# A change to a kernel

A Trainium2 kernel in raw Bass. Each change is traced through the code before it is run; then its result is given, and at the end why.

## The inputs

From the reference program:

~~~python
D_MODEL = 1024
BATCH = 1
SEQ = 1024
DEPTH = 1
CTX_LEN = 256
GRID_W = 64
DN_HEADS = 4
DN_DK = 128
DN_DV = 128
SSM_HEADS = 8
SSM_P = 64
SSM_N = 128
SSM_G = 2
CHUNK = 64
CONV_K = 3
N_EXPERTS = 16
EC_CAPACITY_FACTOR = 2
D_EXPERT = 512
EPS = 1e-6
DN_QK = DN_HEADS * DN_DK
DN_VW = DN_HEADS * DN_DV
SSM_DI = SSM_HEADS * SSM_P
SSM_BC = SSM_G * SSM_N
D_MIX = DN_VW + SSM_DI
CONV_SPLITS = (DN_QK, DN_QK, DN_VW, SSM_DI, SSM_BC, SSM_BC)
CONV_CH = sum(CONV_SPLITS)
REST_SPLITS = (DN_VW, SSM_DI, 2 * DN_HEADS, 2 * DN_HEADS, 2 * SSM_HEADS)
D_IN_PROJ = CONV_CH + sum(REST_SPLITS)
kernel_name = "hybrid_dit_deltanet_ssd_ecmoe"
_drawn_inputs = setup_inputs
def setup_inputs(seed: int = 0) -> dict:
    key = jax.random.key(seed)
    ks = jax.random.split(key, 24)
    f32 = jnp.float32
    def nrm(k, shape, scale):
        return jax.random.normal(k, shape, f32) * scale
    def a_log(k, shape):
        return jnp.log(jax.random.uniform(k, shape, f32, 1.0, 16.0))
    def dt_bias(k, shape):
        dt = jnp.exp(jax.random.uniform(k, shape, f32, float(np.log(1e-3)), float(np.log(1e-1))))
        return dt + jnp.log(-jnp.expm1(-dt))
    return {
        "x": nrm(ks[0], (BATCH, SEQ, D_MODEL), 1.0),
        "c": nrm(ks[1], (BATCH, D_MODEL), 1.0),
        "ctx": nrm(ks[2], (BATCH, CTX_LEN, D_MODEL), 1.0),
        "c_ctx": nrm(ks[3], (D_MODEL,), 1.0),
        "ada_w": nrm(ks[4], (DEPTH, D_MODEL, 6 * D_MODEL), 0.3 * D_MODEL ** -0.5),
        "ada_b": nrm(ks[5], (DEPTH, 6 * D_MODEL), 0.02),
        "norm_g": 1.0 + nrm(ks[6], (DEPTH, 4, D_MODEL), 0.1),
        "w_in": nrm(ks[7], (DEPTH, D_MODEL, D_IN_PROJ), D_MODEL ** -0.5),
        "conv_w": nrm(ks[8], (DEPTH, CONV_CH, CONV_K, CONV_K), 1.0 / CONV_K),
        "conv_b": nrm(ks[9], (DEPTH, CONV_CH), 0.02),
        "dn_A_log": a_log(ks[10], (DEPTH, 2, DN_HEADS)),
        "dn_dt_bias": dt_bias(ks[11], (DEPTH, 2, DN_HEADS)),
        "dn_norm_g": 1.0 + nrm(ks[12], (DEPTH, DN_DV), 0.1),
        "ssm_A_log": a_log(ks[13], (DEPTH, 2, SSM_HEADS)),
        "ssm_dt_bias": dt_bias(ks[14], (DEPTH, 2, SSM_HEADS)),
        "ssm_D": 1.0 + nrm(ks[15], (DEPTH, SSM_HEADS), 0.1),
        "ssm_norm_g": 1.0 + nrm(ks[16], (DEPTH, SSM_DI), 0.1),
        "w_out": nrm(ks[17], (DEPTH, D_MIX, D_MODEL), D_MIX ** -0.5),
        "router_w": nrm(ks[18], (DEPTH, D_MODEL, N_EXPERTS), D_MODEL ** -0.5),
        "exp_w_gate": nrm(ks[19], (DEPTH, N_EXPERTS, D_MODEL, D_EXPERT), D_MODEL ** -0.5),
        "exp_w_up": nrm(ks[20], (DEPTH, N_EXPERTS, D_MODEL, D_EXPERT), D_MODEL ** -0.5),
        "exp_w_down": nrm(ks[21], (DEPTH, N_EXPERTS, D_EXPERT, D_MODEL), D_EXPERT ** -0.5),
    }
def setup_inputs(seed=0):
    import zlib
    import numpy as np
    out = dict(_drawn_inputs(seed))
    spreads = {}
    factors = {'ctx': 31.077,
     'c_ctx': 33.638,
     'conv_b': 3.783,
     'dn_A_log': 3.173,
     'dn_norm_g': 3.249,
     'ssm_D': 30.134,
     'ssm_A_log': 3.371,
     'ssm_dt_bias': 2.968,
     'ssm_norm_g': 3.802}
    for name, (base, spread) in spreads.items():
        noise = np.random.default_rng([zlib.crc32(name.encode()), seed]).standard_normal(out[name].shape)
        drawn = base * np.exp(spread * noise) if base else spread * noise
        out[name] = jnp.asarray(drawn.astype(out[name].dtype))
    for name, factor in factors.items():
        out[name] = (out[name] * factor).astype(out[name].dtype)
    return out
~~~

## The kernel

This version passes the check below. Parts that the changes do not touch are left out, as marked.

~~~python
from contextlib import ExitStack
import concourse.bass as bass
from concourse import mybir
P = 128
F32 = mybir.dt.float32
U32 = mybir.dt.uint32
ALU = mybir.AluOpType
ACT = mybir.ActivationFunctionType
AX = mybir.AxisListType
EPS = 1e-6
NEG = -1.0e30
def hybrid_block(nc, x, c, ctx, c_ctx, ada_w, ada_b, norm_g, w_in, conv_w, conv_b, dn_A_log, dn_dt_bias,
                 dn_norm_g, ssm_A_log, ssm_dt_bias, ssm_D, ssm_norm_g, w_out, router_w,
                 exp_w_gate, exp_w_up, exp_w_down, out):
    T, D = x.shape[1:]
    TC = ctx.shape[1]
    DN_H, DK, SSM_H, SSM_P, SSM_G, GW = 4, 128, 8, 64, 2, 64
    KD = D // P
    NL, NC = T // P, TC // P
# ... lines 20 to 24 left out
    GR = T // GW
# ... lines 26 to 53 left out
    with ExitStack() as es:
# ... lines 55 to 57 left out
        def sem(name):
            if name not in sems:
                sems[name] = es.enter_context(nc.semaphore(name))
            return sems[name]
        ident = sb("ident", [P, P])
        ones = sb("ones", [P, P])
# ... lines 64 to 70 left out
        silu_c = sb("silu_c", [P, KD, 2])
# ... lines 72 to 88 left out
        AREA = 49664
        arena = sb("arena", [P, AREA])
        at = [0]
        vrows = arena[0:NV, 24000:24000 + P]
        srow = arena[0:1, 24200:24256]
        def take(n):
            at[0] += n
            assert at[0] <= AREA, at[0]
            return arena[:, at[0] - n:at[0]]
# ... lines 98 to 101 left out
        VT0 = at[0]
        vtok = take(NT * QK).rearrange("p (t n) -> p t n", t=NT)
        XT0 = at[0]
# ... lines 105 to 107 left out
        xall = arena[:, 0:NT * D].rearrange("p (t n) -> p t n", t=NT)
        hT = take(KD * TA).rearrange("p (k t) -> p k t", k=KD)
        ABLK = 4096
        aring = [arena[:, 11000 + i * ABLK:11000 + (i + 1) * ABLK].rearrange("p (k n) -> p k n", k=KD)
                 for i in range(3)]
        NW = 4
        wring = [take(KD * P).rearrange("p (k n) -> p k n", k=KD) for _ in range(NW)]
        GP = (GR + 2) * (GW + 2)
        CIN0 = at[0]
        cin_l = [take(GP).rearrange("p (r c) -> p r c", c=GW + 2) for _ in range(2)]
        cin_c = [take(TC + 2) for _ in range(2)]
        mrow = arena[0:2, at[0]:at[0] + 2 * D]
        cacc = [take(TA) for _ in range(2)]
        ctmp = take(TA)
        STG0 = at[0]
        stage = [take(QK) for _ in range(2)]
        g32, b32 = (take(3 * BL).rearrange("p (d n) -> p d n", d=3) for _ in range(2))
        zero = arena[:, 49152:49152 + 512]
# ... lines 126 to 134 stand in the diff
        kst = [arena[:, XT0 + i * NT * P:XT0 + (i + 1) * NT * P].rearrange("p (t n) -> p t n", t=NT) for i in range(2)]
        def square(ap):
# ... lines 137 to 148 stand in the diff
        ps = [es.enter_context(nc.psum_tensor(f"ps{i}", [P, 512], F32)) for i in range(8)]
        x_t = x.rearrange("a (t p) d -> (a t) p d", p=P)
        ctx_t = ctx.rearrange("a (t p) d -> (a t) p d", p=P)
        ada_k = ada_w.rearrange("a (k p) n -> (a p) k n", p=P)
        w_k = w_in.rearrange("a (k p) n -> (a p) k n", p=P)
        rw_k = router_w.rearrange("a (k p) n -> (a p) k n", p=P)
        taps_k = conv_w.rearrange("a (m p) i j -> (a p) m (i j)", p=P)
        NAB = 2 * D // 512
        tiles = []
        for i in range(DN_H):
            tiles.append((OFF_K + i * P, "k", i, True))
        for i in range(SSM_G):
            tiles.append((OFF_B + i * P, "B", i, True))
        for i in range(DN_H):
            tiles.append((OFF_Q + i * P, "q", i, False))
        for i in range(SSM_G):
            tiles.append((OFF_C + i * P, "C", i, False))
        for i in range(QK // P):
            tiles.append((OFF_Z + i * P, "zd", i, False))
        for i in range(DI // P - 1):
            tiles.append((OFF_Z + QK + i * P, "zs", i, False))
        for i in range(QK // P):
            tiles.append((OFF_V + i * P, "v", i, True))
        for i in range(DI // P):
            tiles.append((OFF_X + i * P, "x", i, True))
        tiles.append((OFF_Z + QK + DI - P, "zs", DI // P - 1, False))
        NM = len(tiles)
        def is_conv(m):
            return tiles[m][1] not in ("zd", "zs")
        def n_conv(m):
            return sum(is_conv(j) for j in range(m))
# ... lines 180 to 183 left out
        def n_kq(m):
            return sum(tl[1] in "kq" for tl in tiles[:m])
        M_K3, M_Q3, M_Z0, M_V0 = 3, 9, 12, 19
        XG = [(0, 4), (4, 4), (8, 2)]
        assert NL == 8 and NC == 2
        def parts_of(m):
            return [(0, 512), (512, 512)] + ([(1024, TC)] if tiles[m][3] else [])
        jobs = [[] for _ in range(NM + 1)]
        jobs[1] += [("grow", 0, 0), ("grow", 1, 0)]
        for m in range(1, NM + 1):
            kind, i = tiles[m - 1][1:3]
            if kind in ("k", "q"):
                jobs[m] += [("norm", m - 1, part) for part in range(len(parts_of(m - 1)))]
            elif kind in ("v", "x", "B"):
                jobs[m] += [("tok", m - 1, part) for part in range(len(XG))]
            elif kind == "zs":
                jobs[m] += [("ztok", m - 1, part) for part in range(2)]
        for i in range(DN_H):
            jobs[i + 3] += [("ktok", i, part) for part in range(len(XG))]
        for t in range(NT):
            jobs[M_K3 + 3 + t // 2] += [("kk", t, 0)]
        for t in range(NL):
# ... lines 206 to 213 stand in the diff
                AUX[job] = len(AUX)
        N_AUX = len(AUX)
        hflat = arena[:, W0:W0 + NT * D]
        beta_f = beta[:].rearrange("p t d h -> p t (d h)")
        def heads(ap, h=DN_H):
            return ap.rearrange("p (h n) -> p h n", h=h)
        def flat(ap):
# ... lines 221 to 229 left out
        E, AT, Xd, Yd, W, Y, Q, kgT, qgT, QE, ktail, R, U, S = ([] for _ in range(14))
        E8, xdt, xw, hs, ost, XY = ([] for _ in range(6))
# ... lines 232 to 279 left out
        def pe_scan(pe):
            mm = nc.tensor.matmul
            def per_head(out, lhsT, rhs):
                for h in range(DN_H):
                    last = mm(out[:, h * P:(h + 1) * P], lhsT[:, h, :], rhs[:, h, :], start=True, stop=True)
# ... lines 285 to 323 left out
            def outputs(step):
# ... lines 325 to 330 left out
                for h in range(DN_H):
                    o = bC[d][:, h * P:(h + 1) * P]
                    mm(o, qgT[d][:, h, :], S[d][:, h, :], start=True, stop=False)
                    last = mm(o, QE[d][:, h, :], U[d][:, h, :], start=False, stop=True)
# ... lines 335 to 340 left out
            def from_state(step):
# ... lines 342 to 345 left out
                for g in range(SSM_G):
                    last = mm(D_[:, g * 256:(g + 1) * 256], CT[:, g, cols(t)],
                              flat(hs[d][:, g * HPG:(g + 1) * HPG, :]), start=True, stop=True)
                last.then_inc(sem("s_fs"), 1)
            def from_chunk(step):
# ... lines 351 to 354 left out
                for h in range(SSM_H):
                    last = mm(D_[:, h * SSM_P:(h + 1) * SSM_P], E8[d][:, h, :], xdt[d][:, h, :],
                              start=True, stop=True)
                last.then_inc(sem("s_fc"), 1)
            def to_state(step):
# ... lines 360 to 363 left out
                for g in range(SSM_G):
                    last = mm(D_[:, g * 256:(g + 1) * 256], Btok[:, t, g * P:(g + 1) * P],
# ... lines 366 to 446 left out
        def dve_scan(dve, link):
# ... lines 448 to 468 left out
            def block_y(step):
                d, n = step
                dve.wait_ge(sem("s_blk"), part(4, step, 4))
                v.tensor_tensor(Y[d], Y[d], heads(bA[d][:]), ALU.add).then_inc(sem("s_py"), 1)
# ... lines 473 to 476 left out
            def new_s(step):
# ... lines 478 to 482 left out
                else:
                    for h in range(DN_H):
                        last = v.scalar_tensor_tensor(S[d][:, h, :], S[d][:, h, :], eGt[:, t, d, h:h + 1],
                                                      bB[d][:, h * P:(h + 1) * P], ALU.mult, ALU.add)
                last.then_inc(sem("s_s"), 1)
            def new_hs(step):
# ... lines 489 to 493 left out
                else:
                    dve.wait_ge(sem("s_hg"), turn(d, n))
                    last = v.tensor_tensor(flat(hs[d]), flat(hs[d]), D_[:], ALU.add)
# ... lines 497 to 504 left out
            def y_diag(step):
# ... lines 506 to 508 left out
                v.tensor_tensor(ost[d][:, QK:QK + DI], ost[d][:, QK:QK + DI], d_bank("ydiag", step)[:], ALU.add)\
# ... lines 510 to 666 left out
        fb = [take(D) for _ in range(2)]
        bb = [take(D) for _ in range(2)]
        zb_ = [take(DI) for _ in range(2)]
        zt_ = [take(QK).rearrange("p (h n) -> p h n", h=DN_H) for _ in range(2)]
        xr = [take(D) for _ in range(2)]
        mixT = [take(D).rearrange("p (k n) -> p k n", k=KD) for _ in range(2)]
        h2 = [take(D) for _ in range(2)]
        h2T = [take(D).rearrange("p (k n) -> p k n", k=KD) for _ in range(2)]
        rowv = take(3 * D).rearrange("p (r n) -> p r n", r=3)
        assert at[0] <= XT0
# ... lines 677 to 692 left out
        sq, rs, sm = ([take(8) for _ in range(2)] for _ in range(3))
# ... lines 694 to 696 left out
        for _ in range(2):
# ... lines 698 to 702 left out
        xs = [take(D) for _ in range(NX)]
        xsT = [take(D).rearrange("p (k n) -> p k n", k=KD) for _ in range(2)]
        hid = [take(F) for _ in range(2)]
        hidT = [take(F).rearrange("p (k n) -> p k n", k=KF) for _ in range(2)]
        ye = [take(D) for _ in range(2)]
        assert at[0] <= W0 + KD * D
        gu_bank = (2, 6)
        yt = arena[:, 0:NL * D].rearrange("p (t n) -> p t n", t=NL)
# ... lines 711 to 717 left out
        ORD = [NL // 2 - 1 - t // 2 if t % 2 == 0 else NL // 2 + t // 2 for t in range(NL)]
        def scan_over(eng):
            eng.wait_ge(sem("y_zero"), 32 * NL)
            for d in range(2):
                eng.wait_ge(sem(f"st_o{d}"), 16 * NL)
        def sp_tail(sp_):
# ... lines 724 to 752 left out
            def load_in(e):
                s = e % 2
                for j, src in enumerate((wg_e, wu_e)):
# ... lines 756 to 763 left out
            for e in range(E_N):
                if e == 0:
                    sp_.wait_ge(sem("logit"), NL)
                    sp_.wait_ge(sem("y_zero"), 32 * NL)
# ... lines 768 to 778 left out
        def pe_tail(pe):
            mm, tr = nc.tensor.matmul, nc.tensor.transpose
# ... lines 781 to 799 left out
            def router(t):
# ... lines 801 to 804 left out
                for k in range(KD):
                    last = mm(ps[1][:, 0:E_N], h2T[s][:, k, :], rw[:, k, :], start=(k == 0), stop=(k == KD - 1))
                last.then_inc(sem("logit"), 1)
            for t in range(NL):
# ... lines 809 to 821 left out
                for h in range(2):
                    if t == 0:
                        pe.wait_ge(sem(f"wo_in{h}"), 16)
                    for k in range(KD):
                        last = mm(ps[2 + 2 * s + h][:], mixT[s][:, k, :], wo[:, k, h * 512:(h + 1) * 512],
# ... lines 827 to 838 left out
            for r, src in enumerate((topv, topf, topvr, topfr)):
# ... lines 840 to 850 left out
            def gate_up(e, j):
# ... lines 852 to 857 left out
                for k in range(KD):
                    last = mm(ps[gu_bank[s] + j][:], xsT[s][:, k, :], ew[s][j][:, k, :], start=(k == 0), stop=(k == KD - 1))
# ... lines 860 to 867 left out
            def down(e):
# ... lines 869 to 873 left out
                for h in range(2):
                    for k in range(KF):
                        last = mm(ps[4 + h][:], hidT[s][:, k, :], ew[s][2][:, k, h * 512:(h + 1) * 512],
# ... lines 877 to 982 left out
        def dve_tail(dve, link):
# ... lines 984 to 987 left out
            link(v.tensor_tensor(m[:, 2 * KD:6 * KD], m[:, 2 * KD:6 * KD], vcols[:, V_AB + 2 * KD:V_NG], ALU.add))
            v.tensor_tensor(rcol[:, 0, :], m[:, 2 * KD:3 * KD], g[:, 1, :], ALU.mult)
            v.scalar_tensor_tensor(rcol[:, 1, :], m[:, 4 * KD:5 * KD], 1.0, g[:, 2, :], ALU.add, ALU.mult)
            v.tensor_copy(rcol[:, 2, :], m[:, 3 * KD:4 * KD])
            v.tensor_tensor(rcol[:, 3, :], m[:, 5 * KD:6 * KD], g[:, 3, :], ALU.mult).then_inc(sem("rcol"), 1)
            def front(t):
                s = t % 2
                dve.wait_ge(sem(f"m_in{s}"), 64 * (t // 2 + 1))
                link(v.tensor_tensor(fb[s], fb[s], bb[s], ALU.add))
# ... lines 997 to 999 left out
                link(v.tensor_tensor(fb[s][:, QK:D], fb[s][:, QK:D], bb[s][:, QK:D], ALU.add))
# ... lines 1001 to 1015 left out
            def back_sum(t):
                s = t % 2
                dve.wait_ge(sem("bsq"), 5 * t + 2)
                v.tensor_tensor(sm[s][:, 2:3], sm[s][:, 0:1], sm[s][:, 1:2], ALU.add).then_inc(sem("msum"), 1)
            def back_x2(t):
# ... lines 1021 to 1023 left out
                for h in range(2):
                    hs_ = slice(h * 512, (h + 1) * 512)
                    ins = v.scalar_tensor_tensor(x2[:, ORD[t], hs_], ps[2 + 2 * s + h][:], sm[s][:, 2:3], rowv[:, 0, hs_],
                                                 ALU.mult, ALU.mult)
                link(ins)
                dve.wait_ge(sem(f"xr_in{s}"), 16 * (t // 2 + 1))
                v.tensor_tensor(x2[:, ORD[t], :], x2[:, ORD[t], :], xr[s], ALU.add).then_inc(sem("x2"), 1)
            def back_h2(t):
# ... lines 1032 to 1038 left out
                v.tensor_tensor(h2[s], h2[s], rowv[:, 2, :], ALU.add).then_inc(sem("h2"), 1)
# ... lines 1040 to 1083 left out
            link(v.scalar_tensor_tensor(pick[:, 1], pick[:, 1], float(TH), ib, ALU.add, ALU.add))
# ... lines 1085 to 1100 left out
            for t in range(NL):
# ... lines 1102 to 1104 left out
                v.tensor_tensor(yt[:, t, :], yt[:, t, :], x2[:, t, :], ALU.add).then_inc(sem("fin"), 1)
        def pool_tail(pool):
# ... lines 1107 to 1114 left out
            pool.wait_ge(sem("y_zero"), 32 * NL)
# ... lines 1116 to 1121 left out
            for e in range(E_N):
# ... lines 1123 to 1128 left out
                p.indirect_dma_start(y_dram, bass.IndirectOffsetOnAxis(ap=idxT[:, e:e + 1], axis=0), ye[e % 2], None,
                                     compute_op=ALU.add).then_inc(sem("y_sc"), 16)
# ... lines 1131 to 1144 left out
        def staged(job):
            n = [0, 0]
            for k, j in enumerate([j for m in range(NM + 1) for j in jobs[m] if j[0] in ("kk", "qk")]):
# ... lines 1148 to 1152 left out
        def tile_cols(m, n):
            i = tiles[m][2]
            return slice(i * n, (i + 1) * n)
        @block.sync
        def _(sp_):
# ... lines 1158 to 1161 left out
                    .then_inc(sem(f"ada_in{b % 3}"), 16)
            for b in range(3, NAB):
                sp_.wait_ge(sem("ada_used"), b - 2)
                sp_.dma_start(aring[b % 3], ada_k[:, :, b * 512:(b + 1) * 512])\
                    .then_inc(sem(f"ada_in{b % 3}"), 16)
            for t in range(NT):
                src = x_t[t] if t < NL else ctx_t[t - NL]
                sp_.dma_start(xall[:, t, :], src).then_inc(sem(f"tile_in{t // 2}"), 16)
# ... lines 1170 to 1176 stand in the diff
                    .then_inc(sem(f"ada_in{b % 2 + 1}"), 16)
            def batch_loads():
                for i in range(2):
                    sp_.wait_ge(sem(f"stg_out{i}"), 16 * (1 + NB) * NT // 2)
                sp_.wait_ge(sem("g_out"), 80)
                bd = bd_dram.rearrange("w (d r) (b i) -> w d (r b) i", d=2, i=BL)
                R0 = NL * DN_H * NB
                sp_.wait_ge(sem("nrm_mul"), 2 * DN_H)
                for d, pp in enumerate((CTX0, CTX1)):
                    for dst, w in ((g32, 1), (b32, 0)):
                        sp_.dma_start(dst[:, d], bd[w, d, 0:R0]).then_inc(sem("bin"), 16)
                        sp_.dma_start(dst[pp, 2], bd[w, d, R0:]).then_inc(sem("bin"), 16)
                    sp_.dma_start(kbc_f[pp], kb_dram[NL:NT].rearrange("t h b f -> (t h b) f")).then_inc(sem("bin"), 16)
                sp_.dma_start(kb_f, kb_dram[0:NL].rearrange("t h b f -> (t h b) f")).then_inc(sem("bin"), 16)
            def batch_out():
                sp_.wait_ge(sem("blk_dve"), 3)
                for d, pp in enumerate((CTX0, CTX1)):
                    x_lat, x_ctx = (z_f[:, 0], z_f[pp, 2]) if d == 0 else (x1_f, xc1_f[pp])
# ... lines 1195 to 1206 stand in the diff
                        sp_.wait_ge(sem("aux_used"), AUX[(kind, i, part)] + 1)
                        for k, dst in enumerate((g_dram, eg_dram)):
                            for half in range(2):
                                sp_.dma_start(dst[half * 120:(half + 1) * 120], gst[:, (2 * k + half) * P:(2 * k + half + 1) * P])\
                                    .then_inc(sem("g_out"), 16)
                    elif kind == "grow":
                        sp_.wait_ge(sem("aux_used"), AUX[(kind, i, part)] + 1)
                        sp_.dma_start(bd_dram.rearrange("w r p -> r w p"), bst.rearrange("r (w p) -> r w p", w=2))\
                            .then_inc(sem("g_out"), 16)
                    elif kind == "ktok" and part == len(XG) - 1:
                        sp_.wait_ge(sem("aux_used"), AUX[(kind, i, part)] + 1)
                        sp_.dma_start(kt_dram[:, :, cols(i)].rearrange("t p c -> p t c"), kst[i % 2])\
                            .then_inc(sem(f"kst_out{i % 2}"), 16)
                    elif kind == "kk":
                        sp_.wait_ge(sem("aux_used"), AUX[(kind, i, part)] + 1)
                        st = staged((kind, i, part))[0]
                        sp_.dma_start(kk_dram[i], stage[st]).then_inc(sem(f"stg_out{st}"), 16)
                        for b in range(NB):
                            rows = slice(BL * b, BL * (b + 1))
                            sp_.dma_start(kb_dram[i, :, b].rearrange("h (j i) -> j h i", i=BL),
# ... lines 1227 to 1241 stand in the diff
            sp_.wait_ge(sem("ztok_out"), 16 * DI // P)
            sp_scan(sp_)
            sp_tail(sp_)
        def arrived(eng, m):
            s = (m + 1) % NW
            eng.wait_ge(sem(f"w_in{s}"), 16 * ((m + 1) // NW + 1))
        @block.gpsimd
        def _(pool):
            p = nc.gpsimd
            chain = [0]
            def link(ins):
                chain[0] += 1
                ins.then_inc(sem("pool_chain"), 1)
                pool.wait_ge(sem("pool_chain"), chain[0])
            p.memset(ident[:], 0.0).then_inc(sem("c1"), 1)
            p.memset(ones[:], 1.0).then_inc(sem("c1"), 1)
# ... lines 1258 to 1270 left out
            for m in range(NM):
                kind, i, has_ctx = tiles[m][1:]
# ... lines 1273 to 1276 left out
                    p.tensor_tensor(dst, dst, ctmp[:, 0:TA if has_ctx else T], ALU.mult)\
                        .then_inc(sem("nrm_mul"), 1)
                if m == 0:
                    y_zero_t = y_dram.rearrange("(t p) d -> t p d", p=P)
                    pool.wait_ge(sem("zero"), 1)
                    for t in range(NL):
                        for h in range(2):
                            pool.dma_start(y_zero_t[t, :, h * 512:(h + 1) * 512], zero).then_inc(sem("y_zero"), 16)
# ... lines 1285 to 1290 stand in the diff
                                 channel_multiplier=0))
            p.affine_select(out=kbc[CTX1], in_=kbc[CTX1], compare_op=ALU.is_ge, fill=0.0, base=-1, pattern=lower,
                            channel_multiplier=0).then_inc(sem("blk_pool"), 1)
            pool.wait_ge(sem("w_used"), NM + 1)
            pool.wait_ge(sem("aux_used"), N_AUX)
            pool.wait_ge(sem("xy_out"), 128)
            pool_scan(pool)
            pool_tail(pool)
        @block.tensor
        def _(pe):
            mm, tr = nc.tensor.matmul, nc.tensor.transpose
# ... lines 1302 to 1304 left out
            nc.tensor.matmul(ps[1][:, 0:56], ones[0:1, :], srow[0:1, :], start=True, stop=True)\
                .then_inc(sem("vT"), 1)
            pe.wait_ge(sem("silu_c"), 2)
            for b in range(NAB):
# ... lines 1309 to 1311 left out
                for k in range(KD):
                    last = nc.tensor.matmul(ps[2 + b % 2][0:2, :], silu_c[:, k, :], aring[b % 3][:, k, :],
                                            start=(k == 0), stop=(k == KD - 1))
                last.then_inc(sem("ada_used"), 1)
            pe.wait_ge(sem("vcols"), 2 + NAB)
# ... lines 1317 to 1332 left out
            for gi, (o, w) in enumerate(parts_of(0)):
# ... lines 1334 to 1342 left out
            for m in range(NM + 1):
                if m < NM:
# ... lines 1345 to 1349 left out
                    for gi, (o, w) in enumerate(parts_of(m)):
                        for k in range(KD):
                            last = mm(ps[3 * (m % 2) + gi][:, 0:w], wring[(m + 1) % NW][:, k, :],
                                      hT[:, k, o:o + w], start=(k == 0), stop=(k == KD - 1))
                    last.then_inc(sem("w_used"), 1)
                if m == 0:
                    pe.wait_ge(sem("g_dve"), 4)
                    pe.wait_ge(sem("c1"), N_C1)
                    for d in range(2):
                        mm(ps[7][:, d * NT * GD:(d + 1) * NT * GD], cum_mask[:, d, :],
                           ga[:, :, d, :], start=True, stop=True)
                    mm(ps[7][:, 240:480], ones[:], ga[:].rearrange("p t d g -> p (t d g)"),
# ... lines 1362 to 1364 left out
                for job in jobs[m]:
                    kind, i, part = job
                    aux = AUX[job]
                    if aux >= 2:
                        pe.wait_ge(sem("aux_used"), aux - 1)
                    bank = ps[6 + aux % 2]
                    if kind == "grow" and i == 0:
                        pe.wait_ge(sem("g_act"), 5)
                        for k, src in enumerate((G, eG)):
                            for half in range(2):
                                last = tr(bank[0:NT * GD, (2 * k + half) * P:(2 * k + half + 1) * P],
                                          src[:, half * NT // 2:(half + 1) * NT // 2].rearrange("p t d g -> p (t d g)"),
                                          ident[:])
                    elif kind == "grow":
                        pe.wait_ge(sem("g_dve"), 13)
                        for w in range(2):
                            last = tr(bank[0:NT * 2 * DN_H, cols(w)], bd2[:, w].rearrange("p d t h -> p (d t h)"), ident[:])
                    elif kind == "norm":
                        pe.wait_ge(sem("silu"), n_conv(i) + 1)
                        o, w = parts_of(i)[part]
                        last = mm(bank[:, 0:w], ones[:], ctmp[:, o:o + w], start=True, stop=True)
                    elif kind == "tok":
                        pe.wait_ge(sem("silu"), n_conv(i) + 1)
                        src = BT[:, tiles[i][2], :] if tiles[i][1] == "B" else ctmp
                        t0, nt = XG[part]
                        for q in range(nt):
                            last = tr(bank[:, cols(q)], src[:, cols(t0 + q)], ident[:])
                    elif kind == "ztok":
                        pe.wait_ge(sem("zact"), n_z(i) + 1)
                        for q in range(4):
                            last = tr(bank[:, cols(q)], zbuf[z_slot(i)][:, cols(4 * part + q)], ident[:])
                    elif kind == "ktok":
                        pe.wait_ge(sem("nrm_mul"), i + 1)
                        t0, nt = XG[part]
                        for q in range(nt):
                            last = tr(bank[:, cols(q)], kT[:, i, cols(t0 + q)], ident[:])
                    elif kind == "kk":
                        pe.wait_ge(sem("nrm_mul"), DN_H)
                        for h in range(DN_H):
                            last = mm(bank[:, cols(h)], kT[:, h, cols(i)], kT[:, h, cols(i)], start=True, stop=True)
                    elif kind == "qk":
                        pe.wait_ge(sem("nrm_mul"), 2 * DN_H)
                        for h in range(DN_H):
                            last = mm(bank[:, cols(h)], kT[:, h, cols(i)], qT[:, h, cols(i)], start=True, stop=True)
                    elif kind == "cb":
                        pe.wait_ge(sem("silu"), n_conv(M_Z0))
                        for q in range(2):
                            for g in range(SSM_G):
                                last = mm(bank[:, cols(2 * q + g)], BT[:, g, cols(2 * i + q)], CT[:, g, cols(2 * i + q)],
                                          start=True, stop=True)
# ... lines 1415 to 1421 stand in the diff
            pe.wait_ge(sem("aux_used"), N_AUX)
            pe_scan(pe)
            pe_tail(pe)
        @block.scalar
        def _(act):
            a = nc.scalar.activation
            act.dma_start(taps[:], taps_k).then_inc(sem("taps_in"), 16)
            act.dma_start(rw[:], rw_k).then_inc(sem("taps_in"), 16)
            act.wait_ge(sem("vcols"), 2)
            for j, v0 in enumerate((V_C, V_CC)):
                nc.scalar.activation(silu_c[:, :, j], vcols[:, v0:v0 + KD], ACT.Silu).then_inc(sem("silu_c"), 1)
# ... lines 1433 to 1439 left out
            act.wait_ge(sem("vcols"), 2 + NAB + 1)
# ... lines 1441 to 1450 left out
            for gi, (o, w) in enumerate(parts_of(0)):
# ... lines 1452 to 1460 left out
            act.wait_ge(sem("g_dve"), 7)
            nc.scalar.activation(eG[:], G[:], ACT.Exp).then_inc(sem("g_act"), 1)
            nc.scalar.activation(eGt[:], gb[:], ACT.Exp).then_inc(sem("g_act"), 1)
            nc.scalar.activation(wtail[:], ga[:], ACT.Exp).then_inc(sem("g_act"), 1)
            def take_tile(m):
                if m < NM and is_conv(m):
                    ci = n_conv(m)
# ... lines 1468 to 1475 stand in the diff
                        a(cin_c[ci % 2][:, 1:1 + TC], ps[3 * (m % 2) + 2][:, 0:TC], ACT.Copy).then_inc(sem("cin_c"), 1)
                    for gi in range(2):
                        last = a(cin_l[ci % 2][:, 1 + 8 * gi:9 + 8 * gi, 1:1 + GW],
                                 ps[3 * (m % 2) + gi][:].rearrange("p (r c) -> p r c", c=GW), ACT.Copy)
                    last.then_inc(sem("pfree"), 1)
                elif m < NM:
                    zi = n_z(m)
                    act.wait_ge(sem("w_used"), m + 2)
                    if zi in (2, 3):
                        act.wait_ge(sem(f"zb_out{zi % 2}"), 16)
                    elif zi in (4, 5):
                        act.wait_ge(sem(f"zb_out{zi % 2}"), 32)
                    elif zi == 6:
                        act.wait_ge(sem("aux"), AUX[("ztok", m - 2, 1)] + 1)
                    for gi in range(2):
                        last = a(zbuf[z_slot(m)][:, gi * 512:(gi + 1) * 512], ps[3 * (m % 2) + gi][:], ACT.Silu)
                    last.then_inc(sem("zact"), 1)
                    act.wait_ge(sem("zact"), zi + 1)
                    act.sem_inc(sem("pfree"), 1)
                    if tiles[m][1] == "zd":
                        act.dma_start(zt_dram[tiles[m][2]], zbuf[z_slot(m)]).then_inc(sem(f"zb_out{zi % 2}"), 16)
            def take_jobs(m):
                for job in jobs[m]:
                    kind, i, part = job
                    aux = AUX[job]
                    bank = ps[6 + aux % 2]
                    act.wait_ge(sem("aux"), aux + 1)
                    if kind == "grow" and i == 0:
                        last = a(gst, bank[0:NT * GD, :], ACT.Copy)
                    elif kind == "grow":
                        last = a(bst, bank[0:NT * 2 * DN_H, 0:2 * P], ACT.Copy)
                    elif kind == "norm":
                        isk = tiles[i][1] == "k"
                        o, w = parts_of(i)[part]
                        last = a(ctmp[:, o:o + w], bank[:, 0:w], ACT.Ln, scale=1.0 if isk else float(DK),
                                 bias=(eps1 if isk else eps_q)[:])
                    elif kind == "tok":
                        t0, nt = XG[part]
                        if tiles[i][1] == "v" and tiles[i][2] == 0 and part == 0:
                            act.wait_ge(sem("xy_out"), 128)
                        dst = {"v": vtok, "x": xtok, "B": Btok}[tiles[i][1]]
                        last = a(dst[:, t0:t0 + nt, tile_cols(i, P)],
                                 bank[:, 0:nt * P].rearrange("p (t c) -> p t c", c=P), ACT.Copy)
                    elif kind == "ztok":
                        if part == 0 and tiles[i][2] == 0:
                            act.wait_ge(sem("blk_dve"), 2)
                        if part == 0 and 0 < tiles[i][2] < DI // P - 1:
                            act.wait_ge(sem("ztok_out"), 16 * tiles[i][2])
                        last = a(ztok[i == NM - 1][:, 4 * part:4 * part + 4, :], heads(bank[:]), ACT.Copy)
                    elif kind == "ktok":
# ... lines 1526 to 1528 left out
                        last = a(kst[i % 2][:, t0:t0 + nt, :], bank[:, 0:nt * P].rearrange("p (t c) -> p t c", c=P), ACT.Copy)
                    elif kind in ("kk", "qk"):
# ... lines 1531 to 1533 left out
                        last = a(stage[st], bank[:], ACT.Copy)
                    elif kind == "cb":
                        last = a(BT[:, :, cols(2 * i, 2)].rearrange("p g (q n) -> p q g n", q=2),
                                 bank[:].rearrange("p (q g n) -> p q g n", q=2, g=SSM_G), ACT.Copy)
                    elif kind == "late":
                        last = a(mods[:, 2 * KD + 8 * i:2 * KD + 8 * (i + 1), 0], bank[:, 0:8], ACT.Copy)
                    last.then_inc(sem("aux_used"), 1)
                    if kind == "qk":
                        act.wait_ge(sem("aux_used"), aux + 1)
                        act.dma_start(qk_dram[i], stage[st]).then_inc(sem(f"stg_out{st}"), 16)
                    elif kind == "ztok" and part == 1:
                        act.wait_ge(sem("aux_used"), aux + 1)
                        act.dma_start(z_dram[:, :, tile_cols(i, P)].rearrange("t p c -> p t c"), ztok[i == NM - 1])\
                            .then_inc(sem("ztok_out"), 16)
                    if kind == "norm" and part == len(parts_of(i)) - 1:
                        act.wait_ge(sem("aux_used"), aux + 1)
                        a(ctmp[:, 0:o + w], ctmp[:, 0:o + w], ACT.Exp, scale=-0.5).then_inc(sem("nrm_rec"), 1)
            for m in range(NM + 1):
                if m >= 1 and is_conv(m - 1):
                    mm = m - 1
                    col, kind, i, has_ctx = tiles[mm]
                    w = TA if has_ctx else T
                    act.wait_ge(sem("conv"), n_conv(mm) + 1)
                    if n_kq(mm):
                        act.wait_ge(sem("nrm_mul"), n_kq(mm))
                    if kind == "v" and i == 0:
                        act.wait_ge(sem("ztok_out"), 16 * (DI // P - 1))
                    dst = ctmp[:, 0:w] if kind in ("v", "x") else {"k": kT, "q": qT, "B": BT, "C": CT}[kind][:, i, 0:w]
                    bcol = vcols[:, V_CB + col // P:V_CB + col // P + 1]
                    ins = a(dst, cacc[n_conv(mm) % 2][:, 0:w], ACT.Silu, bias=bcol)
                    if kind in ("k", "q"):
                        ins.then_inc(sem("silu_kq"), 1)
                        act.wait_ge(sem("silu_kq"), n_kq(mm) + 1)
                        ins = a(ctmp[:, 0:w], dst, ACT.Square)
                    ins.then_inc(sem("silu"), 1)
# ... lines 1569 to 1580 stand in the diff
        def _(dve):
            chain = [0]
            def link(ins):
                chain[0] += 1
                ins.then_inc(sem("dve_chain"), 1)
                dve.wait_ge(sem("dve_chain"), chain[0])
            v = nc.vector
            v.memset(eps1[:], EPS)
            v.memset(eps_q[:], EPS * DK)
            for i in range(2):
                v.memset(cin_l[i], 0.0).then_inc(sem("pad"), 1)
                v.memset(cin_c[i], 0.0).then_inc(sem("pad"), 1)
# ... lines 1593 to 1595 left out
            for b in range(NAB):
                dve.wait_ge(sem("ada_used"), b + 1)
# ... lines 1598 to 1600 left out
            link(v.tensor_tensor(mods[:, 0:2 * KD, :], ps[1][:, 0:4 * KD].rearrange("p (j w) -> p j w", w=2),
                                 vcols[:, V_AB:V_AB + 2 * KD].unsqueeze(2).to_broadcast([P, 2 * KD, 2]), ALU.add))
            v.scalar_tensor_tensor(gain1[:], mods[:, KD:2 * KD, :], 1.0,
                                   vcols[:, V_NG:V_NG + KD].unsqueeze(2).to_broadcast([P, KD, 2]),
                                   ALU.add, ALU.mult).then_inc(sem("vcols"), 1)
# ... lines 1606 to 1616 left out
            for d in range(2):
                a0, t0 = 2 * DN_H + d * DN_H, 4 * DN_H + d * SSM_H
                for g0, n, c0 in ((0, DN_H, a0), (DN_H, SSM_H, t0)):
                    ins = v.tensor_tensor(ga[:, :, d, g0:g0 + n], gates[:, :, c0:c0 + n],
                                          sbc[:, d * GD + g0:d * GD + g0 + n].unsqueeze(1).to_broadcast([P, NT, n]),
                                          ALU.add)
            link(ins)
# ... lines 1624 to 1628 left out
            link(v.tensor_scalar(beta_f, beta_f, 1.0, None, ALU.add))
            link(v.reciprocal(beta_f, beta_f))
            link(v.tensor_tensor(beta_f, beta_f, gates[:, :, 0:2 * DN_H], ALU.mult))
            v.tensor_scalar(Gf, gbf, 1.0, None, ALU.add).then_inc(sem("g_dve"), 1)
            dve.wait_ge(sem("g_act"), 4)
            link(v.tensor_scalar(Gf, Gf, -1.0, None, ALU.add))
            link(v.tensor_scalar(eGtf, Gf, 0.0, None, ALU.is_equal))
            v.tensor_tensor(Gf, Gf, eGtf, ALU.add)
            link(v.tensor_tensor(eGf, eGf, eGtf, ALU.add))
# ... lines 1638 to 1640 left out
            link(v.scalar_tensor_tensor(spf, gaf, 0.0, Gf, ALU.max, ALU.add))
# ... lines 1642 to 1653 left out
            for d in range(2):
                for w, src in enumerate((beta[:, :, d, :], G[:, :, d, 0:DN_H])):
                    v.tensor_copy(bd2[:, w, d], src).then_inc(sem("g_dve"), 1)
            dve.wait_ge(sem("taps_in"), 32)
            def conv(m):
                col, kind, i, has_ctx = tiles[m]
                ci = n_conv(m)
                tp = taps[:, col // P, :]
                acc = cacc[ci % 2]
                accg = acc[:, 0:T].rearrange("p (r c) -> p r c", c=GW)
                if ci >= 2:
                    dve.wait_ge(sem("silu"), ci - 1)
                if kind == "v" and i < 2:
                    dve.wait_ge(sem("aux"), AUX[("ztok", M_Z0 + 6 - i, 1)] + 1)
                if has_ctx:
                    dve.wait_ge(sem("cin_c"), sum(tiles[j][3] for j in range(m + 1)))
                    link(v.tensor_scalar(acc[:, T:TA], cin_c[ci % 2][:, 0:TC], tp[:, 3:4], None, ALU.mult))
                    for j in (1, 2):
                        link(v.scalar_tensor_tensor(acc[:, T:TA], cin_c[ci % 2][:, j:j + TC], tp[:, 3 + j:4 + j],
                                                    acc[:, T:TA], ALU.mult, ALU.add))
                dve.wait_ge(sem("pfree"), m + 1)
                link(v.tensor_scalar(accg, cin_l[ci % 2][:, 0:GR, 0:GW], tp[:, 0:1], None, ALU.mult))
                for j in range(1, 9):
                    ins = v.scalar_tensor_tensor(accg, cin_l[ci % 2][:, j // 3:j // 3 + GR, j % 3:j % 3 + GW],
                                                 tp[:, j:j + 1], accg, ALU.mult, ALU.add)
# ... lines 1679 to 1697 stand in the diff
            def slots(fn):
                for pp, d, back in ((ALL, 0, 1), (ALL, 1, -1), (CTX0, 2, 1), (CTX1, 2, -1)):
                    last = fn(pp, d, back)
                return last
            dve.wait_ge(sem("bin"), 16 * 11)
            v.memset(yo_f[2 * BL:P, 2], 0.0)
            link(slots(lambda pp, d, back: v.tensor_tensor(
                yo4[pp, d], g32[pp, d][:, ::back].unsqueeze(1).to_broadcast([pp.stop - pp.start, BL, BL]),
                g32[pp, d][:, ::back].unsqueeze(2).to_broadcast([pp.stop - pp.start, BL, BL]), ALU.subtract)))
            v.tensor_scalar(flat(yo_f), flat(yo_f), 0.0, None, ALU.min).then_inc(sem("blk_dve"), 1)
# ... lines 1708 to 1711 left out
            ins = slots(lambda pp, d, back: v.tensor_tensor(
                yo_f[pp, d], yo_f[pp, d], ((kb_f, kb1_f, kbc_f)[d])[pp][:, ::back], ALU.mult))
            ins.then_inc(sem("blk_dve"), 1)
            dve.wait_ge(sem("blk_dve"), 2)
            for i in range(2):
                dve.wait_ge(sem(f"kst_out{i}"), 16 * DN_H // 2)
            for d in range(3):
                ins = v.tensor_scalar(z4[:, d], yo4[:, d].rearrange("p j i -> p i j"), -1.0, None, ALU.mult)
            link(ins)
            v.memset(z_f[:, :, ::BL + 1], 1.0)
            for j in range(1, BL - 1):
                n = BL - 1 - j
                tm = tmp_f[:, 0:3 * n * j].rearrange("p (d i c) -> p d i c", d=3, c=j)
                link(v.tensor_tensor(tm, yo4[:, :, j, j + 1:BL].unsqueeze(3).to_broadcast([P, 3, n, j]),
                                     z4[:, :, j, 0:j].unsqueeze(2).to_broadcast([P, 3, n, j]), ALU.mult))
                link(v.tensor_tensor(z4[:, :, j + 1:BL, 0:j], z4[:, :, j + 1:BL, 0:j], tm, ALU.subtract))
            for i in range(2):
                dve.wait_ge(sem(f"stg_out{i}"), N_STAGED[i])
            v.tensor_copy(x1_f, z_f[:, 1][:, ::-1])
# ... lines 1731 to 1742 stand in the diff
            dve_scan(dve, link)
            dve_tail(dve, link)
def kernel(**inputs):
    import concourse.bacc as bacc
    import numpy as np
    from concourse.bass_utils import run_bass_kernel_spmd
    names = ["x", "c", "ctx", "c_ctx", "ada_w", "ada_b", "norm_g", "w_in", "conv_w", "conv_b", "dn_A_log",
             "dn_dt_bias", "dn_norm_g", "ssm_A_log", "ssm_dt_bias", "ssm_D", "ssm_norm_g", "w_out", "router_w",
# ... lines 1751 to 1759 left out
~~~

## The check

Each version is built for the chip and then run in the instruction-level simulator with its race detector on. The run must end, and the outputs must be finite and agree with the reference within bounds. A version can fail by a data race, a semaphore race, a deadlock, NaN or inf, wrong values, a read of memory that it has not written, or a refusal by the build. The simulator fills memory that was never written with NaN and refuses most reads of bytes that still belong to an earlier tile.

## Change 1, to the kernel above

~~~diff
--- before.py
+++ after.py
@@ -126,9 +126,8 @@
         assert at[0] <= 49152
         LB = 256
         NLB = 4 * D // LB
-        lring = [arena[:, XT0 + 1024 + i * KD * LB:XT0 + 1024 + (i + 1) * KD * LB].rearrange("p (k n) -> p k n", k=KD)
-                 for i in range(2)]
-        lsum = [arena[:, o:o + LB] for o in [CIN0 + i * LB for i in range(4)] + [VT0 + i * LB for i in range(NLB - 4)]]
+        lring = [arena[:, VT0 + i * KD * LB:VT0 + (i + 1) * KD * LB].rearrange("p (k n) -> p k n", k=KD) for i in range(2)]
+        lsum = [arena[:, o + i * LB:o + (i + 1) * LB] for o in (XT0 + 3584, 48128) for i in range(4)]
         gst = arena[0:NT * GD, VT0 + 4096:VT0 + 4096 + 512]
         bst = arena[0:NT * 2 * DN_H, VT0 + 4096 + 512:VT0 + 4096 + 768]
         bd2 = arena[:, VT0 + 4096 + 768:VT0 + 4096 + 928].rearrange("p (w d t h) -> p w d t h", w=2, d=2, h=DN_H)
@@ -137,12 +136,12 @@
             return ap.rearrange("p (j i) -> p j i", i=BL)
         yo_f = arena[:, VT0:VT0 + 3072].rearrange("p (d f) -> p d f", d=3)
         z_f = arena[:, VT0 + 3072:VT0 + 6144].rearrange("p (d f) -> p d f", d=3)
-        tmp_f = arena[:, CIN0 + 2048:CIN0 + 2768]
         kb_f = arena[:, XT0 + 2560:XT0 + 3584]
         kb1_f = arena[:, XT0 + 3584:XT0 + 4608]
         kbc_f = ctmp[:, 0:1024]
         x1_f = arena[:, STG0:STG0 + 1024]
-        xc1_f = arena[:, CIN0 + 1024:CIN0 + 2048]
+        xc1_f = kb_f
+        tmp_f = kb1_f[:, 0:720]
         CTX0, CTX1 = slice(0, BL), slice(BL, 2 * BL)
         zbuf = [cacc[i][:, 0:T] for i in range(2)]
         ztok = [ctmp[:, 0:T].rearrange("p (t n) -> p t n", t=NL), arena[:, 48128:48128 + T].rearrange("p (t n) -> p t n", t=NL)]
@@ -206,8 +205,9 @@
             jobs[M_Q3 + 3 + t // 2] += [("qk", t, 0)]
         for t in range(NL // 2):
             jobs[M_Q3 + 4 + t] += [("cb", t, 0)]
-        for b in range(4):
-            jobs[M_V0 + min(b, 1)].insert(max(b - 1, 0), ("late", b, 0))
+        N_LATE = [1, 1, 1, 1, 2, 2, 1, 1, 1, 1, 1, 3]
+        for i, m in enumerate((6, 8, 12, 14)):
+            jobs[m] += [("late", i, 0)]
         AUX = {}
         for m in range(NM + 1):
             for job in jobs[m]:
@@ -1170,7 +1170,7 @@
             sp_.dma_start(wring[0][:, :, 0:NGATE], w_k[:, :, OFF_GATE:OFF_GATE + NGATE]).then_inc(sem("w_in0"), 16)
             def late_load(b):
                 if b < 2:
-                    sp_.wait_ge(sem("blk_dve"), 2)
+                    sp_.wait_ge(sem("ada_used"), NAB)
                 else:
                     sp_.wait_ge(sem("late"), b - 1)
                 sp_.dma_start(lring[b % 2], ada_k[:, :, NAB * 512 + b * LB:NAB * 512 + (b + 1) * LB])\
@@ -1195,12 +1195,18 @@
                     for x_, lat, ctx_ in ((0, x_lat, x_ctx), (1, yo_f[:, d], yo_f[pp, 2])):
                         sp_.dma_start(xy_dram[d, x_, 0:NL].rearrange("t h b f -> (t h b) f"), lat).then_inc(sem("xy_out"), 16)
                         sp_.dma_start(xy_dram[d, x_, NL:NT].rearrange("t h b f -> (t h b) f"), ctx_).then_inc(sem("xy_out"), 16)
+            n_late = 0
             for m in range(NM):
                 s = (m + 1) % NW
                 if m + 1 >= NW:
                     sp_.wait_ge(sem("w_used"), m + 1 - NW + 1)
                 col = tiles[m][0]
                 sp_.dma_start(wring[s], w_k[:, :, col:col + P]).then_inc(sem(f"w_in{s}"), 16)
+                if m >= NW - 1:
+                    upto = min(sum(N_LATE[:m - NW + 2]) + 2, NLB)
+                    for b in range(n_late, upto):
+                        late_load(b)
+                    n_late = upto
                 mj = m - 4
                 for kind, i, part in (jobs[mj] if mj >= 0 else []):
                     if kind == "grow" and i == 0:
@@ -1227,15 +1233,8 @@
                                           heads(stage[st])[rows, :, rows]).then_inc(sem(f"stg_out{st}"), 16)
                 if m == M_K3 + 11:
                     batch_loads()
-                if m == M_Z0 + 6:
-                    late_load(0)
-                    late_load(1)
                 if m == M_Z0 + 7:
                     batch_out()
-                    late_load(2)
-                if M_Z0 + 8 <= m < M_Z0 + 12:
-                    for b in range(4 * (m - M_Z0 - 8) + 3, min(4 * (m - M_Z0 - 8) + 7, NLB)):
-                        late_load(b)
             sp_.wait_ge(sem("w_used"), NM + 1)
             sp_.wait_ge(sem("aux_used"), N_AUX)
             sp_.wait_ge(sem("xy_out"), 128)
@@ -1285,6 +1284,7 @@
             kb, kb1, kbc = square(kb_f), square(kb1_f), square(kbc_f)
             upper, lower = [[-1, BL], [1, BL]], [[1, BL], [-1, BL]]
             pool.wait_ge(sem("bin"), 16 * 11)
+            pool.wait_ge(sem("aux"), AUX[("late", 2, 0)] + 1)
             link(p.affine_select(out=kb1, in_=kb, compare_op=ALU.is_ge, fill=0.0, base=-1, pattern=lower, channel_multiplier=0))
             link(p.affine_select(out=kb, in_=kb, compare_op=ALU.is_ge, fill=0.0, base=-1, pattern=upper, channel_multiplier=0))
             link(p.affine_select(out=kbc[CTX0], in_=kbc[CTX0], compare_op=ALU.is_ge, fill=0.0, base=-1, pattern=upper,
@@ -1415,7 +1415,7 @@
                     elif kind == "late":
                         pe.wait_ge(sem("late"), NLB // 4 * (i + 1))
                         for q in range(8):
-                            last = mm(bank[:, q:q + 1], lsum[4 * i + q // 2][:, (q % 2) * P:(q % 2 + 1) * P], ones[:, 0:1],
+                            last = mm(bank[:, q:q + 1], lsum[(4 * i + q // 2) % 8][:, (q % 2) * P:(q % 2 + 1) * P], ones[:, 0:1],
                                       start=True, stop=True)
                     last.then_inc(sem("aux"), 1)
             pe.wait_ge(sem("pfree"), NM)
@@ -1468,8 +1468,6 @@
                     act.wait_ge(sem("w_used"), m + 2)
                     if ci == 0:
                         act.wait_ge(sem("pad"), 4)
-                    if tiles[m][1] == "v" and tiles[m][2] == 0:
-                        act.wait_ge(sem("pad"), 8)
                     if ci >= 2:
                         act.wait_ge(sem("conv"), ci - 1)
                     if tiles[m][3]:
@@ -1569,12 +1567,8 @@
                 if m == M_Z0:
                     act.wait_ge(sem("blk_dve"), 1)
                     a(yo_f, yo_f, ACT.Exp).then_inc(sem("blk_exp"), 1)
-                if m == M_V0:
-                    take_jobs(m)
-                    take_tile(m)
-                else:
-                    take_tile(m)
-                    take_jobs(m)
+                take_tile(m)
+                take_jobs(m)
             act_scan(act)
             act_tail(act)
         @block.vector
@@ -1679,19 +1673,23 @@
                     if j < 8:
                         link(ins)
                 ins.then_inc(sem("conv"), 1)
-            for m in range(M_Z0):
-                conv(m)
             def late(b):
-                blk = lring[b % 2]
+                blk, out = lring[b % 2], lsum[b % 8]
                 dve.wait_ge(sem(f"ada_in{b % 2 + 1}"), 16 * (b // 2 + 2))
-                if b == 4:
-                    dve.wait_ge(sem("xy_out"), 128)
-                link(v.tensor_scalar(lsum[b], blk[:, 0, :], silu_c[:, 0, 0:1], None, ALU.mult))
+                if b >= 8:
+                    dve.wait_ge(sem("aux"), AUX[("late", b // 4 - 2, 0)] + 1)
+                link(v.tensor_scalar(out, blk[:, 0, :], silu_c[:, 0, 0:1], None, ALU.mult))
                 for k in range(1, KD):
-                    ins = v.scalar_tensor_tensor(lsum[b], blk[:, k, :], silu_c[:, k, 0:1], lsum[b], ALU.mult, ALU.add)
+                    ins = v.scalar_tensor_tensor(out, blk[:, k, :], silu_c[:, k, 0:1], out, ALU.mult, ALU.add)
                     if k < KD - 1:
                         link(ins)
                 ins.then_inc(sem("late"), 1)
+            b = 0
+            for m in range(M_Z0):
+                conv(m)
+                for _ in range(N_LATE[m]):
+                    late(b)
+                    b += 1
             yo4 = yo_f.rearrange("p d (j i) -> p d j i", i=BL)
             z4 = z_f.rearrange("p d (j i) -> p d j i", i=BL)
             ALL = slice(0, P)
@@ -1731,12 +1729,6 @@
             v.tensor_copy(xc1_f[CTX1], z_f[CTX1, 2][:, ::-1])
             slots(lambda pp, d, back: v.tensor_copy(yo4[pp, d], z4[pp, d].rearrange("p i c -> p c i")[:, ::back, ::back]))\
                 .then_inc(sem("blk_dve"), 1)
-            for b in range(NLB):
-                late(b)
-            dve.wait_ge(sem("aux"), AUX[("late", 0, 0)] + 1)
-            for i in range(2):
-                v.memset(cin_l[i], 0.0).then_inc(sem("pad"), 1)
-                v.memset(cin_c[i], 0.0).then_inc(sem("pad"), 1)
             for m in range(M_V0, NM - 1):
                 conv(m)
             dve.wait_ge(sem("g_dve"), 9)
~~~

### Trace

1. The hunks, in order.
 - Buffers: `lring` moves to VT0 + i*2048 (KD*LB = 8*256), i in 0..1. `lsum` becomes 8 slots, four at XT0+3584 and four at 48128.
 - `tmp_f` and `xc1_f` move from CIN0 to `kb1_f[:, 0:720]` and `kb_f`.
 - Jobs: the four "late" jobs go to jobs[6], [8], [12], [14]. `N_LATE` sums to 16 = NLB (4*1024/256).
 - SP: `late_load` waits `ada_used` >= NAB for b<2, and loads are issued in the m loop from m = 3.
 - Pool: one extra wait on `aux` before the affine_selects.
 - PE: `lsum` index taken mod 8.
 - ACT: the `pad` >= 8 wait goes and the M_V0 order becomes uniform.
 - DVE: `late(b)` interleaved with conv(0..11), the end loop and the cin memsets removed.

2. SP load order. `upto` at m is sum(N_LATE[:m-2])+2. At m=3: N_LATE[:1] gives 1+2=3, so loads b=0,1,2. m=4: 4, b=3. m=5: 5. m=6: 6. m=7: N_LATE[:5]=6, so 8. m=8: N_LATE[:6]=8, so 10. m=9: 11; m=10: 12; m=11: 13; m=12: 14; m=13: 15; m=14: min(18,16)=16. All 16 are issued.
 Load b waits `late` >= b-1, so the ring slot of b-2 is consumed. At m=3 load 2 waits late>=1, which needs late(0) after conv(0). Conv(0) needs PE tile 0 (`w_in` slot 1, issued at m=0) and ACT. Before the load, SP waits `w_used` >= 1 (m+1-NW+1). No later SP item is needed for conv(0).

3. Could SP deadlock against PE? At iteration m, up to 13, the last load is b = upto-1 = sum(N_LATE[:m-2])+1, waiting late >= sum(N_LATE[:m-2]), that is convs 0..m-3 with their late parts complete. Conv(m-3) needs tile m-3 and its weights, issued at iteration m-3. Late parts through m-3 need loads up to sum-1, issued by then. For b>=8 the late part also waits aux of job ("late", b//4-2).
 Late(8) runs after conv(m): cumulative counts are 1,2,3,4,6,8,9,10,11,12,13,16. Late(8) is in m=6, after conv(6). It waits for the aux of ("late",0), in jobs[6], which needs `late` >= 4, done at m=3. PE reaches jobs[6] after tile 6's matmul and earlier jobs of m<=6. PE at tile 6 needs `w_in` for tile 6, issued at iteration 6, while SP at iteration 9 waits for late >= 9. PE's matmul on tile m uses banks 3*(m%2), waiting pfree, so tile 6 needs ACT's release of tile 4. That needs cin slots, waiting `conv` >= ci-1 at ci=4, that is conv(2).. earlier than late(8). No cycle there.

4. Late jobs in detail. jobs[8] ("late",1) waits late>=8, given by late(7) at the end of conv(5). jobs[12] ("late",2) waits late>=12: cumulative 12 at m=9. jobs[14] ("late",3) waits late>=16, after conv(11). Late(12) in m=10's pass (cumulative 13 means b=12 there) waits aux of ("late",1) in jobs[8]. PE at jobs[8] precedes, needing among others conv/silu of tile 7. Late(8..11) reuse slots 0..3, read by job 0; late(12..15) reuse slots 4..7, read by job 1. `aux` is posted by the matmul's completion, so the reuse is ordered.

5. Does jobs[8] PE need DVE past late(12)? Jobs up to jobs[8] in the aux order include norm for tile 7 (kind q), ktok, and kk t in jobs[6+t//2]: 6..8. These wait on `nrm_mul` from Pool for earlier tiles (norm on `silu`) and on `aux_used`. `kk` waits nrm_mul>=4 = k tiles. `late` 0 in jobs[6] adds an entry after kk(0), kk(1). ACT frees banks in order in `take_jobs`. ACT at kk waits stg_out for the stages; SP writes those at mj = m-4, so SP at iteration 10 stores jobs[6]. SP at iteration 10 before its jobs waits late >= 11-... load 11 waits late>=10, conv(7). ACT at kk(2), kk(3) in jobs[7] uses staging slots freed by SP iteration 10 and its stg_out.
 Conv(7) needs tile 7's `pfree`, `cin`: ACT take_tile(7), which precedes take_jobs(7) in ACT's loop. ACT reaches m=7 after take_jobs(6), whose stages are the first two. SP iteration 10 needs late>=10, that is conv(7)+late(9). Late(9) waits aux late 0 in jobs[6]: done by PE after kk(0),kk(1), whose stages are initially free, or at most by the bank alternation `aux_used` aux-1. Conv(7) waits silu>=6 only. This holds.

6. Iteration 11 of SP: loads b=12, waiting late>=11, conv(8)+late(10). Conv(8) needs ACT take_tile(8), after take_jobs(7), which waits stg_out for kk(2), kk(3), from SP iteration 10's tail. SP at 10 reaches there by step 5. Iteration 12: b=13 waits late>=12, conv(9); ACT take_tile(9) comes after take_jobs(8), kk(4), kk(5), needing stores of kk(2), kk(3) at SP iteration 11 (jobs[7]). ok. Iteration 13: b=14 waits late>=13, conv(10), ACT take_tile(10) after take_jobs(9), needing SP iteration 12. Late(12) needs aux of late 1 in jobs[8]: PE after kk(4),(5), before it `aux_used` on kk(4), which needs stage stores at SP iteration 11. Iteration 14: `upto` 16, b=15 waits late>=14. Late(13) follows conv(11) (b=13,14,15). Conv(11) needs ACT take_tile(11) after take_jobs(10) (kk(8),(9)), requiring SP iteration 13's stores (jobs[9]); fine. SP iteration 14 then does jobs[10] and batch_loads at m = M_K3+11 = 14.

7. Do batch_loads collide with the late buffers? They write g32, b32, ctmp (`kbc_f`), and `kb_f` at XT0+2560..3584. `lsum` slots 0..3 start at XT0+3584, adjacent and disjoint. `kb1_f` XT0+3584..4608 equals slots 0..3, written by Pool after aux of ("late",2), the last reader of slots 0..3 (late 8..11). Later writers of slots 0..3: none, since 12..15 take slots 4..7. Slots 4..7 are 48128..49152, which is ztok[1], written by ACT only for i == NM-1, the last tile. PE's late 3 read is at jobs[14], and ACT's copy of late 3 posts before that.

8. Do kst[0], kst[1] overlap slots 0..3? kst is XT0 + i*NT*P = 1280 wide each: XT0..XT0+2560. Below 3584, clear. The first use of XT0+3584 and VT0: xall occupies arena 0..10240; aring 11000..23288; vrows at 24000. VT0's numeric value is behind left-out lines, so whether it lies under xall or aring is open. `late_load` 0 waits `ada_used` >= NAB, which covers aring reads. It is also issued at m=3 after `w_used` >= 1, and w_used counts from the gate matmul (which reads hT after all xall transposes), so xall readers on PE have completed. hT is taken after XT0's region and does not overlap VT0.

9. xall's DVE or ACT readers: the statistics feed the transposed input, so PE's gate matmul follows them; the normalisation lines are left out, but hT is derived from them. vrows and srow at 24000..24256: their readers, `vT`, feed vcols, before hT. mrow is at CIN-side and untouched.

10. `lring` at VT0..VT0+4096 against others: gst at VT0+4096.. is adjacent and disjoint; bst, bd2 follow. yo_f is VT0..VT0+3072, z_f 3072..6144. yo_f is written by DVE after late(15) on the same engine; late(15)'s last op increments `late` without a link before the `v.memset(yo_f[2*BL:P,2])`. The memset covers VT0+2048..3072, which is lring[1], and late(15) reads lring[1]. Does anything between wait on it? DVE waits `bin` >= 176, which does not depend on late 15. This is a WAR on the same engine, but the memset's columns are those that late(15) reads at k=0..3, and these ops are linked. The kernel elsewhere issues WAR unlinked: conv's accumulation after unlinked final ops. Also the final k=7 stt of late(15) precedes the memset and the later ops.

11. late(b) first op writes `out` while conv's last op is unlinked; different buffers. Conv(m+1) after late likewise. `late(b)` writes lsum in place with links. `ada_in` counts: lring index b%2 uses semaphore ada_in1 or 2, threshold 16*(b//2+2); for b=0, 32: NAB=4, so ada_in1 had block 1 only (block 0,3 on ada_in0), 16 prior. Matches. Semaphore reuse waits: load b+2 is issued after late b. Clean.

12. xc1_f = kb_f: DVE writes xc1_f[CTX1] after `v.tensor_copy(x1_f…)`; kb_f's readers are Pool's affine_select (posted by `blk_pool`) and DVE's own multiply (before, `blk_dve` 2). kb1_f likewise read in that multiply, and tmp_f writes kb1_f[:,0:720] after `dve.wait_ge(sem("blk_dve"), 2)`. Closed. xtok also lives at XT0 upward; its ACT writes come with x tiles, after tok waits `xy_out` 128 at v tile 0. The `xy_out` DMA of xc1_f thus precedes xtok writes.

13. cin pads: the re-memset existed because CIN0 was overwritten by lsum 0..3, tmp_f and xc1_f. None of these now touch CIN, so borders stay zero, and `pad` >= 4 suffices. The M_V0 order change: ACT take_tile(19) now before jobs; no pad wait remains. ctx columns likewise.

14. Pool's new wait: aux of late 2 in jobs[12]; Pool then waits bin first, from SP iteration 14. PE's jobs[12] needs Pool's norms of earlier q tiles: nrm_mul for m<=9 comes earlier in Pool's loop, and the batch code stands after the m loop. ACT at M_Z0=12 first waits blk_dve>=1, before take_tile(12) and jobs[12]. blk_dve 1 needs `bin`, SP iteration 14, whose `batch_loads` waits stg_out for all (1+NB)*NT/2 kk stores: jobs[10], done by SP at 14. `bin` also covers g_out. SP iteration 14 needs w_used >= 12: PE tile 10 done. DVE's blk_dve 1 follows late(15), whose load is issued at iteration 14 before batch_loads and needs late>=14: late(13) needs aux late 1 only. No cycle: PE's jobs[12] need not come first.

15. AUX order and bank: late jobs 0..2 precede; the ACT "late" copy writes `mods[:, 2*KD+8i...,0]` as before. PE's `aux` thresholds use AUX positions, consistent. `staged` counts only kk, qk.

16. Weighing. The riskiest new access is `yo_f`/`lring` reuse at step 10 with slots 0..3 passing to Pool's kb1 at step 7, closed by the links inside late(15) and by `aux` of ("late",2). The forecast is that the run ends with right values.

Verdict before the run: it passes the check (chance of passing: 77 in 100).

### Result

The version failed with a data race.

~~~text
RaceCondition: Single-core race (core 0)
WRITE(arena) without proper synchronization with prior op READ(arena) which is PE instruction #474, but this WRITE is only synchronized with PE instructions through #473.
Prior Instruction I-2041 :  PE Matmult wait:S[late]>=8 out=[dt.float32@ps7_set:[[512, 128], [1, 1]]] in=[dt.float32@ones_set:[[128, 128], [1, 1]], dt.float32@arena_set+48128:[[49664, 128], [1, 128]]] start_tensor_calc=True stop_tensor_calc=True tile_size=(128, 128) tile_position=(0, 0) 
Current Instruction I-5506 : ACT Activation wait:S[stg_out1]>=160 out=[dt.float32@arena_set+48204:[[49664, 128], [1, 512]]] in=[dt.float32@ps6_set:[[512, 128], [1, 512]], 0, 1, 0] func=ActivationFunctionType.Copy  update:S[aux_used]++1
~~~

## Trying a fix

ACT writes `stage[1]`, columns 48204 to 48716, from ps6, ordered only after PE #473; PE #474 reads `lsum` at 48128 as a `late` job (`late`>=8, so job 1). With QK = 512, `stage` spans 47692 to 48716, and `g32`, `b32` follow. The change put slots 4..7 at 48128 to 49152, across them. In jobs[8] the late matmul comes right after kk 5, whose `aux` alone lets ACT write. Step 7 compared these slots with `ztok[1]` only. The slots need 1024 columns that are free meanwhile. XT0+2560 to XT0+4608, after `kst`, holds all eight. Slots 0..3 then become `kb_f`, whose load must wait for late 2; slots 4..7 become `kb1_f`, so Pool must wait for late 3. Late 2 must also precede ACT's `blk_dve` wait at M_Z0, which needs `bin`.

~~~diff
--- before.py
+++ after.py
@@ -128,5 +128,5 @@
         NLB = 4 * D // LB
         lring = [arena[:, VT0 + i * KD * LB:VT0 + (i + 1) * KD * LB].rearrange("p (k n) -> p k n", k=KD) for i in range(2)]
-        lsum = [arena[:, o + i * LB:o + (i + 1) * LB] for o in (XT0 + 3584, 48128) for i in range(4)]
+        lsum = [arena[:, XT0 + 2560 + i * LB:XT0 + 2560 + (i + 1) * LB] for i in range(8)]
         gst = arena[0:NT * GD, VT0 + 4096:VT0 + 4096 + 512]
         bst = arena[0:NT * 2 * DN_H, VT0 + 4096 + 512:VT0 + 4096 + 768]
@@ -207,5 +207,5 @@
             jobs[M_Q3 + 4 + t] += [("cb", t, 0)]
         N_LATE = [1, 1, 1, 1, 2, 2, 1, 1, 1, 1, 1, 3]
-        for i, m in enumerate((6, 8, 12, 14)):
+        for i, m in enumerate((6, 8, 11, 14)):
             jobs[m] += [("late", i, 0)]
         AUX = {}
@@ -1188,4 +1188,5 @@
                         sp_.dma_start(dst[pp, 2], bd[w, d, R0:]).then_inc(sem("bin"), 16)
                     sp_.dma_start(kbc_f[pp], kb_dram[NL:NT].rearrange("t h b f -> (t h b) f")).then_inc(sem("bin"), 16)
+                sp_.wait_ge(sem("aux"), AUX[("late", 2, 0)] + 1)
                 sp_.dma_start(kb_f, kb_dram[0:NL].rearrange("t h b f -> (t h b) f")).then_inc(sem("bin"), 16)
             def batch_out():
@@ -1285,5 +1286,5 @@
             upper, lower = [[-1, BL], [1, BL]], [[1, BL], [-1, BL]]
             pool.wait_ge(sem("bin"), 16 * 11)
-            pool.wait_ge(sem("aux"), AUX[("late", 2, 0)] + 1)
+            pool.wait_ge(sem("aux"), AUX[("late", 3, 0)] + 1)
             link(p.affine_select(out=kb1, in_=kb, compare_op=ALU.is_ge, fill=0.0, base=-1, pattern=lower, channel_multiplier=0))
             link(p.affine_select(out=kb, in_=kb, compare_op=ALU.is_ge, fill=0.0, base=-1, pattern=upper, channel_multiplier=0))
~~~

No late sum touches `stage`, `g32` or `b32` any more. Late 2 in jobs[11] needs `late` >= 12, reached after conv(9), and kk 8's evacuation, which SP iteration 13 enables, so the new SP wait in iteration 14 closes no cycle. Pool's later wait delays only `blk_pool`, which ACT does not need before jobs[14]. The remaining risk is left-out users of the new columns, which the first race may have hidden. Chance of passing: 77 in 100.

The patched version passed the check.

The pass confirms that the sums clear the staging columns and that the moved job closes no wait cycle; no hunk was run alone, and nothing was run on a chip. The patch cures the fault. It orders more than the change did: the `kb_f` load waits for late 2, Pool for late 3. "`aux` alone lets ACT write" is false: the message also shows `stg_out1`, which does not cover PE #474.

## Why change 1 failed

The rule, from the message, is that overlapping accesses by two engines, at least one of them a write, need an order that semaphores give, directly or through other engines. Before change 1, `lsum` lay at CIN0 and VT0, clear of `stage`, so no such order was needed. A chip is exposed too (not run): engines synchronise only through semaphores, and the `kk` copies can overwrite sums that PE has yet to read. A wait for the reported pair alone would not do: the `kk` copies of jobs[7] come after late(4) to late(7), by ACT's wait on `conv`, and before PE's late 1, by `aux_used`, so they overwrite parts of slots 4 to 6 in any timing.

The trace in hindsight. Step 7 went wrong. "Slots 4..7 are 48128..49152, which is ztok[1]" took one known alias for the only occupant. The same step names `g32` and `b32` as written by `batch_loads`, then places only `kb_f`.

The printed `take` calls put `stage`, `g32` and `b32` last before `assert at[0] <= 49152`, so the top of that range was suspect. Adding widths that the uses imply settles it: kT 5120, qT 4096, BT 2560, CT 2048, vtok 5120, xtok 5120, Btok 2560, hT 10240, wring 4096, cin 2892, cacc 2560, ctmp 1280 make 47692. That equals the `stage[0]` start inferred from the message.

Steps 5 and 6 followed the staging stores only for deadlock and did not ask where `stage` lies. Step 16 then named safe accesses as the riskiest. Step 10's example from `conv` is no unlinked reuse: successive convs alternate between the two `cacc` buffers, and the wait on `silu` guards each return to one. For the change as it was, the claim in step 7 about `kb1_f` and slots 0 to 3 holds, and so does step 4's ordering of slot reuse. In the patched version slots 4 to 7 are the ones under `kb1_f`, and Pool's wait moves to late 3 accordingly.

To carry over. When scratch in a hand-laid arena moves to another place or another time, list every buffer covering those columns and check which are live then; an alias that was safe late may not be safe early.
